# Two mixed attention layers: latent and dilated, then gated-delta and retention heads

A Trainium2 kernel in Tile, and a series of changes to it. Each change is traced through the code, then its result is given.

The first layer runs latent and dilated attention heads. The second runs retention heads and then bidirectional gated-delta heads, and an output projection with normalisation ends it. Projections load a raw weight panel into one of two `wraw` slots, split it in `split_w` into `whi` and `wlo` (two slots each), and run three matmuls per product into PSUM. In `gdn_heads` the stages of a head are generators, and `interleave` emits their steps sorted by `t0 + (t1 - t0) * (j + 0.5) / n`. The inverse and scan of head `i - 1` run beside the key, query, value and lane stages of head `i`. Semaphores are derived from the accesses to each tile, slots are handed out per tag in the order of first writes, and a slot is free again when its tile's accesses are done.

## The inputs

The reference program's inputs, by name, type and shape:

~~~text
x: float32 [1, 1024, 1024]
positions: int32 [1, 1024]
even_w_in: float32 [1, 1024, 6208]
even_q_norm: float32 [1, 768]
even_w_uq: float32 [1, 768, 1536]
even_kv_norm: float32 [1, 256]
even_w_ukv: float32 [1, 256, 2048]
even_w_out: float32 [1, 2048, 1024]
even_ln_w: float32 [1, 1024]
even_ln_b: float32 [1, 1024]
odd_w_in: float32 [1, 1024, 7200]
odd_conv_w: float32 [1, 5, 3072]
odd_a_log: float32 [1, 2, 8]
odd_dt_bias: float32 [1, 2, 8]
odd_gdn_norm: float32 [1, 128]
odd_ret_norm_w: float32 [1, 1024]
odd_ret_norm_b: float32 [1, 1024]
odd_w_out: float32 [1, 2048, 1024]
odd_ln_w: float32 [1, 1024]
odd_ln_b: float32 [1, 1024]
~~~

## The kernel

This version passes the check below. Parts that the changes do not touch are left out, as marked.

~~~python
import math
from contextlib import ExitStack
from itertools import chain
import numpy as np
import concourse.bass as bass
import concourse.tile as tile
from concourse import mybir
from concourse._compat import with_exitstack
F32 = mybir.dt.float32
F32R = mybir.dt.float32r
I32 = mybir.dt.int32
AF = mybir.ActivationFunctionType
ALU = mybir.AluOpType
AX = mybir.AxisListType
PSUM = bass.MemoryType.PSUM
DRAM = bass.MemoryType.DRAM
S = 1024
D = 1024
H = 8
KT = 8
LN_EPS = 1e-5
RMS_EPS = 1e-6
L2_EPS = 1e-6
ALPHA = 4.0 ** 0.25
NEG = -1.0e30
MLA_SCALE = 192.0 ** -0.5
DIL_SCALE = 128.0 ** -0.5
TWO_PI = 2.0 * math.pi
# ... lines 29 to 31 left out
MAGIC = 12582912.0
PI_LO = 3.1415925
def _const_common():
    p = np.arange(128)
    cols = {}
    cols["ident"] = np.eye(128)
    cols["ones"] = np.ones((128, 128))
    inv128 = (10000.0 ** (-np.arange(0, 128, 2) / 128)).astype(np.float32)
    inv64 = (10000.0 ** (-np.arange(0, 64, 2) / 64)).astype(np.float32)
    cols["f128"] = inv128[p % 64][:, None]
    cols["f64"] = inv64[p % 32][:, None]
    cols["mhalf"] = np.full((128, 1), -0.5)
    cols["sgn"] = np.where(p < 64, 1.0, -1.0)[:, None]
    return cols
# ... lines 46 to 65 left out
def _pack(cols):
    off, parts, o = {}, [], 0
    for k, v in cols.items():
        off[k] = (o, v.shape[1])
        o += v.shape[1]
        parts.append(v.astype(np.float32))
    return off, np.ascontiguousarray(np.concatenate(parts, axis=1))
def _const_odd():
    p = np.arange(128)
    c = p[None, :]
    cols = {}
    cols["lei"] = p[:, None] <= c
    cols["gei"] = p[:, None] >= c
    return {k: v.astype(float) for k, v in cols.items()}
def _const_ret():
    p = np.arange(128)
    g = 1.0 - 2.0 ** (-5.0 - np.arange(8))
    cols = {}
    rel = np.abs(p[:, None] - p[None, :])
    cols["gam"] = np.concatenate([0.125 * x ** rel for x in g], axis=1)
    cols["qd"] = np.concatenate(
        [np.where(p[:, None] < 64, x ** (p[None, :] + 1.0), x ** (128.0 - p[None, :])) for x in g], axis=1)
    cols["kd"] = np.stack([0.125 * x ** y for x in g for y in (127.0 - p, 1.0 * p)], axis=1)
    cols["hsel"] = np.stack([p // 32 % 2 == 0, p // 32 % 2 == 1], axis=1).astype(float)
    return cols
CR_OFF, CR = _pack(_const_ret())
CO_OFF, CO = _pack(_const_odd())
CE_OFF, CE = _pack(_const_even())
CC_OFF, CC = _pack(_const_common())
PV_OFF = {"cnorm": (0, 8), "conv": (8, 120), "gdn": (128, 1), "ret": (129, 16)}
DIL_RATIO = 0.65
ZE = 3
class Ker:
    def __init__(self, ctx, tc, A, dbg):
        self.ctx, self.tc, self.nc, self.A, self.dbg = ctx, tc, tc.nc, A, dbg
        self.dma_i = 0
    def pool(self, stack, name, side="left", space=None, bufs=1):
        kw = dict(name=name, bufs=bufs)
        if space is not None:
            kw["space"] = space
        else:
            kw["side"] = side
        kw["reuse_waits"] = "tile"
        return stack.enter_context(self.tc.tile_pool(**kw))
    def load(self, out, in_):
        self.nc.sync.dma_start(out=out, in_=in_)
    def load_r(self, out, in_):
        self.nc.gpsimd.dma_start(out=out, in_=in_)
    def dump(self, name, ap, src):
        if self.dbg is not None and name in self.dbg:
            self.nc.sync.dma_start(out=ap(self.dbg[name]), in_=src)
    def lo_of(self, eng, lo, src, hi):
        eng.tensor_tensor(lo, src, hi.bitcast(F32), ALU.subtract)
    def split_w(self, src, n, nm, own=None):
        nc = self.nc
        raw = self.wp.tile([128, 512], F32, tag="wraw", name="wr" + nm, bufs=2)
        self.load(raw[:, :n], src)
        P, tag, bufs = (own, "own", 1) if own else (self.wp, "w", 2)
        hi = P.tile([128, 512], F32R, tag=tag + "hi", name="wh" + nm, bufs=bufs)
        lo = P.tile([128, 512], F32R, tag=tag + "lo", name="wl" + nm, bufs=bufs)
        nc.scalar.activation(hi[:, :n], raw[:, :n], AF.Copy)
        self.lo_of(nc.gpsimd, lo[:, :n], raw[:, :n], hi[:, :n])
        return hi, lo
    def rsqrt(self, ap, n):
        p = ap.shape[0]
        self.nc.gpsimd.tensor_tensor(ap, ap, self.cc("mhalf")[:p].to_broadcast([p, n]), ALU.pow)
    def mm3(self, out, lh, ll, rh, rl, start, stop):
        mm = self.nc.tensor.matmul
        mm(out, lhsT=lh, rhs=rh, start=start, stop=False)
        mm(out, lhsT=lh, rhs=rl, start=False, stop=False)
        mm(out, lhsT=ll, rhs=rh, start=False, stop=stop)
    def acc(self, shape=(128, 512), name="acc"):
        self.accs.append(self.accs.pop(0))
        return self.accs[-1].tile(list(shape), F32, tag="acc", name=name)
    def proj(self, src, nm, xh, xl, nk, m=128):
        ps = []
        for _ in self.proj_steps(ps, src, nm, xh, xl, nk, m):
            pass
        return ps
    def proj_steps(self, ps, src, nm, xh, xl, nk, m=128):
        ps += [self.acc() for _ in range(2)]
        per = 512 // m
        for k0 in range(0, nk, per):
            k1 = min(nk, k0 + per)
            wh, wl = self.split_w(src[:, m * k0:m * k1], m * (k1 - k0), nm)
            for half in range(2):
                cs = slice(512 * half, 512 * half + 512)
                for k in range(k0, k1):
                    ks = slice(m * (k - k0), m * (k - k0) + m)
                    self.mm3(ps[half][:m], wh[:, ks], wl[:, ks], xh[:, k, cs], xl[:, k, cs], k == 0, k == nk - 1)
                if half == 0 or k1 < nk:
                    yield
    def cc(self, name):
        o, n = CC_OFF[name]
        return self.cct[:, o:o + n]
    def ce(self, name):
        o, n = CE_OFF[name]
        return self.cet[:, o:o + n]
    def co(self, name):
        o, n = CO_OFF[name]
        return self.cot[:, o:o + n]
    def rope_tables(self, posf, fcol, C, Sn, tp):
        nc = self.nc
        v = nc.vector
        ang = tp.tile([128, S], F32, tag="rt1", name="ang")
        k = tp.tile([128, S], F32, tag="rt2", name="rk")
# ... lines 172 to 182 left out
    def rope(self, ps, C, Sn, half, hi, lo, tp, eng=None):
        nc = self.nc
        cs = slice(512 * half, 512 * half + 512)
        t1 = tp.tile([128, 512], F32, tag="rp1", name="rp1", bufs=2)
        t2 = tp.tile([128, 512], F32, tag="rp2", name="rp2", bufs=1)
        nc.vector.tensor_tensor(t1, ps, C[:, cs], ALU.mult)
        nc.vector.tensor_tensor(t2[0:64], ps[64:128], Sn[64:128, cs], ALU.mult)
        nc.vector.tensor_tensor(t2[64:128], ps[0:64], Sn[0:64, cs], ALU.mult)
        nc.gpsimd.tensor_tensor(t1, t1, t2, ALU.add)
        nc.scalar.activation(hi, t1, AF.Copy)
        self.lo_of(eng or nc.gpsimd, lo, t1, hi)
    def silu2(self, ps, w2, tp):
        nc = self.nc
        nc.scalar.activation(w2, ps, AF.Tanh, scale=0.5)
        nc.vector.scalar_tensor_tensor(w2, w2, 1.0, ps, ALU.add, ALU.mult)
    def z_block(self, wz, xh, xl, w2, tp, nm):
        for _ in self.z_steps(wz, xh, xl, w2, tp, nm):
            pass
    def z_steps(self, wz, xh, xl, w2, tp, nm):
        ps = []
        yield from self.proj_steps(ps, wz, nm, xh, xl, KT)
        for half in range(2):
            self.silu2(ps[half], w2[:, 512 * half:512 * half + 512], tp)
        yield
def weave(a, b, ratio):
    due = 0.0
    for _ in a:
        due += ratio
        while due >= 1.0:
            next(b, None)
            due -= 1.0
    for _ in b:
        pass
def interleave(jobs):
    order = sorted((t0 + (t1 - t0) * (j + 0.5) / n, i) for i, (_, n, t0, t1) in enumerate(jobs) for j in range(n))
    for _, i in order:
        next(jobs[i][0], None)
    for job in jobs:
        for _ in job[0]:
            pass
def dil_qk(K, h, i, st):
    P = st["pool"]
    dst = [P.tile([128, S], F32R, tag="qk"[i] + s, name=f"d{i}{s}{h}", bufs=2) for s in "hl"]
    st["qk"[i], h] = dst
    ps = []
    yield from K.proj_steps(ps, K.A[("w_qb", "w_kb")[i]][h], f"d{i}_{h}", st["xh"], st["xl"], KT)
    for half in range(2):
        cs = slice(512 * half, 512 * half + 512)
        K.rope(ps[half], st["C"], st["Sn"], half, dst[0][:, cs], dst[1][:, cs], P)
    yield
def dil_feed(K, h, st):
    if h < st["n"]:
        for i in range(2):
            yield from dil_qk(K, h, i, st)
        w2 = st["w2", h] = st["pool"].tile([128, S], F32, tag="w2", name=f"dw2{h}", bufs=2)
        yield from K.z_steps(K.A["w_z0"][8 + h], st["xh"], st["xl"], w2, st["pool"], f"dz{h}")
def mla_gates(K, heads, P, tag, st):
    for h in heads:
        ps = []
        yield from K.proj_steps(ps, K.A["w_z0"][h], f"mz{h}", st["xh"], st["xl"], KT)
        for half in range(2):
            w2 = P.tile([128, 512], F32, tag=tag, name=f"zw2{h}", bufs=2)
            K.silu2(ps[half], w2, P)
            K.load(st["wdram"][h][:, 512 * half:512 * half + 512], w2)
        yield
def dil_head(K, h, st):
    nc, tc = K.nc, K.tc
    P = st["pool"]
    A = K.A
# ... lines 252 to 259 left out
    stat = P.tile([128, 2, 2, 8], F32, tag="stat", name=f"stat{h}", bufs=2)
    nm = P.tile([128, 2, 8], F32, tag="nm", name=f"nm{h}", bufs=2)
    pt = {}
    for fam in range(2):
        for b in range(2):
            sc = K.psS.tile([128, 4, 256], F32, tag="S", name="dsc")
            pr = P.tile([128, 4, 256], F32, tag="P", name=f"dp{h}{fam}{b}", bufs=4)
# ... lines 267 to 299 left out
    mp = K.psT.tile([128, 512], F32, tag="T", name="mp")
# ... lines 301 to 305 left out
    sg = P.tile([128, 4, 2, 2, 4], F32, tag="sg", name="sg", bufs=2)
# ... lines 307 to 309 left out
    sn = P.tile([128, 4, 2, 2], F32, tag="sn", name="sn", bufs=2)
# ... lines 311 to 315 left out
    w = P.tile([128, 6, 4, 2], F32, tag="wst", name="wst", bufs=2)
# ... lines 317 to 328 left out
    fe = P.tile([128, 4, 2, 4], F32, tag="fe", name="fe", bufs=2)
# ... lines 330 to 332 left out
    mb = K.psT.tile([128, 512], F32, tag="T", name="mb")
# ... lines 334 to 337 left out
    f1 = P.tile([128, 8], F32, tag="f1", name="f1", bufs=2)
# ... lines 339 to 342 left out
    for fam in (1, 0):
        T = [P.tile([128, 16, 128], F32R, tag="T" + s, name=f"T{fam}{s}{h}", bufs=1) for s in "hl"]
        for b in range(2):
# ... lines 346 to 350 left out
            for i in range(0, 4, 2):
                tp = K.psT.tile([128, 4, 128], F32, tag="T", name="dT")
# ... lines 353 to 364 left out
        ot = K.psS.tile([128, 4, 256], F32, tag="S", name="ot")
        if fam == 1:
            T2 = [t.rearrange("p (r a b) c -> p r a b c", r=4, a=2) for t in T]
            for rp in range(2):
# ... lines 369 to 374 left out
                u = P.tile([128, 2, 256], F32, tag="u", name="u", bufs=2)
# ... lines 376 to 399 left out
def latents(K, xh, xl, ch, cl, P, fill):
    kv = latent_part(K, xh, xl, ch, cl, P, 6, 2, 256.0)
    q = latent_part(K, xh, xl, ch, cl, P, 0, 6, 768.0)
    for _ in range(8):
        next(kv)
    for _ in range(4):
        for g in (kv, q, q):
            next(g)
    for _ in range(16):
        next(q)
    weave(q, fill, 2.0)
def latent_part(K, xh, xl, ch, cl, P, lo, n, dim):
    nc = K.nc
    rs = P.tile([128, 8], F32, tag="rs", name=f"rs{lo}", bufs=2)
    craw = [P.tile([128, S], F32, tag="craw", name=f"craw{lo + j}", bufs=6) for j in range(n)]
    sq = [P.tile([128, 512], F32, tag="sq", name=f"sq{lo}{i}", bufs=2) for i in range(2)]
    for j in range(n):
        pp = []
        yield from K.proj_steps(pp, K.A["w_c"][lo + j], f"c{lo + j}", xh, xl, KT)
        for half in range(2):
# ... lines 420 to 424 left out
            else:
                t = P.tile([128, 512], F32, tag="sqt", name="sqt", bufs=2)
# ... lines 427 to 429 left out
    ps = K.psT.tile([128, 512], F32, tag="T", name="ssq")
# ... lines 431 to 441 left out
    rb = P.tile([128, S], F32, tag="rb", name=f"rb{lo}", bufs=1)
# ... lines 443 to 453 left out
def key_rope(K, xh, xl, C, Sn, krh, krl, tp):
    nc = K.nc
    ps = K.proj(K.A["w_kr"], "kr", xh, xl, KT)
    for half in range(2):
        cs = slice(512 * half, 512 * half + 512)
        K.rope(ps[half], C, Sn, half, krh[:, cs], krl[:, cs], tp)
    for o in (32, 96):
        nc.gpsimd.memset(krl[o:o + 32, :].bitcast(F32), 0.0)
def query_ropes(K, ch, cl, C, Sn, qrdram, tp, qp):
    def finish(hp, ps):
        hl = [qp.tile([128, S], F32R, tag="qr" + s, name="qrt" + s, bufs=2) for s in "hl"]
        for half in range(2):
            cs = slice(512 * half, 512 * half + 512)
            K.rope(ps[half], C, Sn, half, hl[0][:, cs], hl[1][:, cs], tp, K.nc.vector)
        for i in range(2):
            K.nc.gpsimd.dma_start(out=qrdram[hp, i], in_=hl[i].bitcast(F32))
# ... lines 470 to 479 left out
def mla_values(K, p, st):
    nc = K.nc
    P, ch, cl = st["pool"], st["ch"], st["cl"]
    v = [P.tile([128, 8, 256], F32R, tag="v" + s, name=f"mv{s}{p}", bufs=2) for s in "hl"]
# ... lines 484 to 495 left out
def mla_feed(K, h, st, hd):
    nc = K.nc
    P, A = st["pool"], K.A
    ch, cl = st["ch"], st["cl"]
    q = [P.tile([128, S], F32R, tag="q" + s, name=f"mq{s}{h}", bufs=2) for s in "hl"]
    k = [P.tile([128, S], F32R, tag="k" + s, name=f"mk{s}{h}", bufs=2) for s in "hl"]
    qr = P.tile([128, S], F32R, tag="qr", name=f"mqr{h}", bufs=2)
# ... lines 503 to 506 left out
    w2 = P.tile([128, S], F32, tag="w2", name=f"mw2{h}", bufs=2)
# ... lines 508 to 525 left out
def mla_scores(K, t, st, hd):
    nc = K.nc
    P = st["pool2"]
# ... lines 529 to 531 left out
    sc = K.psS.tile([128, S], F32, tag="S", name="msc")
# ... lines 533 to 540 left out
    m = P.tile([128, 4], F32, tag="m", name="mm", bufs=4)
    nc.vector.reduce_max(m[:, 0:1], sc, axis=AX.X)
    nc.vector.tensor_scalar(m[:, 1:2], m[:, 0:1], -MLA_SCALE, None, ALU.mult)
    p = P.tile([128, S], F32, tag="P", name="mp", bufs=3)
# ... lines 545 to 548 left out
def mla_heads(K, NM, st, hd):
    nc = K.nc
    P = st["pool"]
    pr, Ts, mo = {}, {}, {}
    N = 8 * NM
    pr[0] = mla_scores(K, 0, st, hd[0])
    feed = vals = iter(())
    P = st["pool2"]
    pmo = K.accs.pop()
    for n in range(N + 2):
# ... lines 559 to 561 left out
        if n >= 2:
            p = n // 2 - 1
            ph, pt = p // 4, p % 4
            if n % 2 == 0:
                mo[p] = pmo.tile([128, 256], F32, tag="acc", name="mo")
            T = Ts[p]
# ... lines 568 to 584 left out
        if n % 2 == 0:
            Ts[n // 2] = [[P.tile([128, 4, 256], F32R, tag="T" + s, name=f"mT{s}", bufs=2) for s in "hl"]
                          for _ in range(2)]
        a = n % 2
        for hf in range(2):
            tp = K.psT.tile([128, 4, 128], F32, tag="T", name="mTp")
# ... lines 591 to 601 left out
def out_proj(K, ydram, w_out, xsrc, lnw, lnb, order, stack, xT=None, dst=None):
    nc = K.nc
    P = K.pool(stack, "op", side="right")
    wb = [P.tile([128, D], F32, name="ln" + s) for s in "wb"]
    for th in range(2):
        hs = [P.tile([128, D], F32, tag="h", name=f"h{th}{i}", bufs=5) for i in range(4)]
        yt = {}
        for c in range(2):
            cs = slice(512 * c, 512 * c + 512)
            acc = [K.psG.tile([128, 512], F32, tag="G", name="opg") for _ in range(2)] + [K.acc([128, 512], "opa") for _ in range(2)]
            for n, kt in enumerate(order):
                if c == 0:
                    raw = P.tile([128, 512], F32, tag="yraw", name="yraw", bufs=3)
                    K.load(raw, ydram[kt][:, 512 * th:512 * th + 512])
                    yh = P.tile([128, 512], F32R, tag="yh", name="yh", bufs=16)
                    yl = P.tile([128, 512], F32R, tag="yl", name="yl", bufs=16)
# ... lines 618 to 633 left out
        for i in (2, 3, 0, 1):
            h = hs[i]
            stt = P.tile([128, 2, 6], F32, tag="bns", name="bns", bufs=2)
            for c in range(2):
                nc.vector.bn_stats(stt[:, c], h[:, 512 * c:512 * c + 512])
            mv = P.tile([128, 2], F32, tag="mv", name="mv", bufs=2)
# ... lines 640 to 647 left out
            if xT is not None:
                for j in range(2):
                    tp = K.psT.tile([128, 4, 128], F32, tag="T", name="oT")
# ... lines 651 to 655 left out
def gates(K, xh, xl, G, stack):
    nc = K.nc
    v, act = nc.vector, nc.scalar.activation
    P = K.pool(stack, "gat", side="right")
    raw = P.tile([128, S], F32, name="baraw")
# ... lines 661 to 663 left out
    ba = P.tile([128, 8, 64], F32, name="ba")
    tp = K.psT.tile([128, 8, 64], F32, tag="T", name="baT")
# ... lines 666 to 668 left out
    vec = P.tile([128, 2, 16], F32, name="gvec")
# ... lines 670 to 674 left out
    bt = P.tile([128, 8, 16], F32, name="bt")
# ... lines 676 to 679 left out
    u = P.tile([128, 8, 16], F32, name="gu")
    e = P.tile([128, 8, 16], F32, name="ge")
    t = P.tile([128, 8, 16], F32, name="gt")
    s = P.tile([128, 8, 16], F32, name="gs")
# ... lines 684 to 698 left out
    g = P.tile([128, 128], F32, name="gg")
    for d in range(2):
        v.tensor_scalar(order(g)[:, :, d], e[:, :, 8 * d:8 * d + 8], -1.0, None, ALU.mult)
    ps = K.psT.tile([128, 512], F32, tag="T", name="gcp")
    gv = g.rearrange("p (h d t) -> p d h t", h=8, d=2)
    for d, m in ((0, "lei"), (1, "gei")):
        nc.tensor.matmul(ps[:, 64 * d:64 * d + 64], lhsT=K.co(m), rhs=gv[:, d], start=True, stop=True)
    nc.tensor.matmul(ps[:, 128:256], lhsT=K.cc("ones"), rhs=g, start=True, stop=True)
    gc = G["gc"]
    v.tensor_copy(gc.rearrange("p (h d t) -> p d h t", h=8, d=2), ps[:, 0:128].rearrange("p (d h t) -> p d h t", d=2, h=8))
    gl = P.tile([128, 128], F32, name="gl")
    v.tensor_copy(gl, ps[:, 128:256])
    act(G["egl"], gl, AF.Exp)
    act(G["egc"], gc, AF.Exp)
    v.tensor_scalar(G["negc"], G["egc"], -1.0, None, ALU.mult)
    v.tensor_tensor(gl, gl, gc, ALU.subtract)
    act(G["bdk"], gl, AF.Exp)
    v.tensor_tensor(G["bdk"], G["bdk"], G["beta"], ALU.mult)
    tp = K.psT.tile([128, 512], F32, tag="T", name="gcT")
    nc.tensor.transpose(tp[:, 0:128], gc, K.cc("ident"))
    gr = P.tile([128, 128], F32, name="gcr")
    act(gr, tp[:, 0:128], AF.Copy)
    K.load(G["gcd"], gr)
def conv_silu(K, P, blk, xh, xl, nm, res):
    nc = K.nc
    cin = P.tile([128, S + 4], F32, tag="cin", name="cin" + nm, bufs=2)
    nc.gpsimd.memset(cin[:, 0:2], 0.0)
    nc.gpsimd.memset(cin[:, S + 2:S + 4], 0.0)
    ps = []
    yield from K.proj_steps(ps, K.A["w_qkv"][blk], nm, xh, xl, KT)
    for half in range(2):
        nc.scalar.activation(cin[:, 2 + 512 * half:2 + 512 * half + 512], ps[half], AF.Copy)
    acc = P.tile([128, S], F32, tag="cacc", name="cacc" + nm, bufs=1)
    cw = lambda j: K.pv["conv"][:, 5 * blk + j:5 * blk + j + 1]
    for half in range(2):
        o = 512 * half
        a, b = acc[:, o:o + 512], P.tile([128, 512], F32, tag="ctap", name="ctap" + nm, bufs=1)
        nc.scalar.activation(a, cin[:, o:o + 512], AF.Copy, scale=cw(0))
        nc.scalar.activation(b, cin[:, o + 1:o + 513], AF.Copy, scale=cw(1))
        nc.gpsimd.tensor_tensor(a, a, b, ALU.add)
        for j in range(2, 5):
            nc.vector.scalar_tensor_tensor(a, cin[:, o + j:o + j + 512], cw(j), a, ALU.mult, ALU.add)
    th = cin[:, :S]
    nc.scalar.activation(th, acc, AF.Tanh, scale=0.5)
    nc.vector.scalar_tensor_tensor(acc, th, 1.0, acc, ALU.add, ALU.mult)
    res += [acc, th]
    yield
def to_tokens(K, src, dst, scale=1.0):
    nc = K.nc
    for j in range(2):
        tp = K.psT.tile([128, 4, 128], F32, tag="T", name="tT")
        for e in range(4):
            c = 512 * j + 128 * e
            nc.tensor.transpose(tp[:, e], src[:, c:c + 128], K.cc("ident"))
        nc.scalar.activation(dst[:, 4 * j:4 * j + 4], tp, AF.Copy, scale=scale)
        yield
def to_channels(K, src, dst):
    nc = K.nc
    for j in range(2):
        tp = K.psT.tile([128, 4, 128], F32, tag="T", name="cT")
        for e in range(4):
            nc.tensor.transpose(tp[:, e], src[:, 4 * j + e], K.cc("ident"))
        nc.scalar.activation(dst[:, 512 * j:512 * j + 512], tp.rearrange("p a b -> p (a b)"), AF.Copy)
        yield
def token_sumsq(K, P, src, rs):
    jk = P.tile([128, 128], F32, tag="jk", name="jk", bufs=2)
    for t in range(8):
        K.nc.scalar.activation(jk, src[:, t], AF.Square, accum_out=rs[:, t:t + 1])
def rows8(rs):
    return rs.rearrange("p (t o) -> p t o", o=1).to_broadcast([128, rs.shape[1], 128])
def unit_rows(K, P, tk, scale):
    v = K.nc.vector
    rs = P.tile([128, 8], F32, tag="rs", name="rs", bufs=2)
    token_sumsq(K, P, tk, rs)
    v.tensor_scalar(rs, rs, 4.0 * L2_EPS, None, ALU.add)
    K.rsqrt(rs, 8)
    if scale != 1.0:
        v.tensor_scalar(rs, rs, scale, None, ALU.mult)
    v.tensor_tensor(tk, tk, rows8(rs), ALU.mult)
def gdn_col(st, h):
    G = st["G"]
    return lambda n, d, t: G[n][:, 16 * h + 8 * d + t:16 * h + 8 * d + t + 1]
def gdn_pre(K, h, st):
    nc = K.nc
    P, G = st["pool"], st["G"]
    v, act = nc.vector, nc.scalar.activation
    col = gdn_col(st, h)
    AT = P.tile([128, 2, 8, 128], F32, tag="AT", name=f"AT{h}", bufs=2)
    qg = P.tile([128, 2, S], F32, tag="qg", name=f"qg{h}", bufs=2)
    st["AT", h], st["qg", h] = AT, qg
    for d in range(2):
        Dm = P.tile([128, 8, 128], F32, tag="D", name=f"D{h}", bufs=1)
        u = 16 * h + 8 * d
        K.load(Dm.rearrange("p t c -> p (t c)"),
               G["gcd"][u:u + 8, :].rearrange("(o u) c -> o (u c)", o=1).to_broadcast([128, 1024]))
        act(qg[:, d], Dm.rearrange("p t c -> p (t c)"), AF.Exp)
        for t in range(8):
            v.tensor_scalar(Dm[:, t], Dm[:, t], col("gc", d, t), 0.0, ALU.subtract, ALU.min)
        act(Dm, Dm, AF.Exp)
        nc.gpsimd.tensor_tensor(AT[:, d], Dm, K.co(("lei", "gei")[d]).rearrange("p (o c) -> p o c", o=1)
                                .to_broadcast([128, 8, 128]), ALU.mult)
        yield
def gdn_keys(K, h, st):
    nc = K.nc
    P = st["pool"]
    v, mm = nc.vector, nc.tensor.matmul
    col = gdn_col(st, h)
    kT = P.tile([128, S], F32, tag="kT", name=f"kT{h}", bufs=2)
    kt = P.tile([128, 8, 128], F32, tag="kt", name=f"kt{h}", bufs=2)
    st["kT", h], st["kt", h] = kT, kt
    r = []
    yield from conv_silu(K, P, 8 + h, st["xh"], st["xl"], f"g1_{h}", r)
    yield from to_tokens(K, r[0], kt)
    unit_rows(K, P, kt, 1.0)
    yield
    yield from to_channels(K, kt, kT)
    NP = P.tile([128, 2, 8, 128], F32, tag="NP", name=f"NP{h}", bufs=2)
    st["NP", h] = NP
    for j in range(2):
        gp = K.psT.tile([128, 4, 128], F32, tag="T", name="gp")
        for e in range(4):
            c = slice(512 * j + 128 * e, 512 * j + 128 * e + 128)
            mm(gp[:, e], lhsT=kT[:, c], rhs=kT[:, c], start=True, stop=True)
        for d in range(2):
            for e in range(4):
                t = 4 * j + e
                v.scalar_tensor_tensor(NP[:, d, t], gp[:, e], col("nbeta", d, t), st["AT", h][:, d, t],
                                       ALU.mult, ALU.mult)
        yield
def gdn_queries(K, h, st):
    nc = K.nc
    P = st["pool"]
    v, mm = nc.vector, nc.tensor.matmul
    AT, qg, kT = st["AT", h], st["qg", h], st["kT", h]
    r = []
    yield from conv_silu(K, P, h, st["xh"], st["xl"], f"g0_{h}", r)
    tk = r[1].rearrange("p (t c) -> p t c", c=128)
    yield from to_tokens(K, r[0], tk)
    unit_rows(K, P, tk, 128.0 ** -0.5)
    yield
    qT = r[0]
    yield from to_channels(K, tk, qT)
    for j in range(2):
        ap = K.psT.tile([128, 4, 128], F32, tag="T", name="ap")
        for e in range(4):
            c = slice(512 * j + 128 * e, 512 * j + 128 * e + 128)
            mm(ap[:, e], lhsT=kT[:, c], rhs=qT[:, c], start=True, stop=True)
        for d in range(2):
            ts = slice(4 * j, 4 * j + 4)
            v.tensor_tensor(AT[:, d, ts], ap, AT[:, d, ts], ALU.mult)
        yield
    for d in range(2):
        nc.gpsimd.tensor_tensor(qg[:, d], qg[:, d], qT, ALU.mult)
    yield
def gdn_values(K, h, st):
    P = st["pool"]
    vt = st["vt", h] = P.tile([128, 8, 128], F32, tag="vt", name=f"vt{h}", bufs=2)
    r = []
    yield from conv_silu(K, P, 16 + h, st["xh"], st["xl"], f"g2_{h}", r)
    yield from to_tokens(K, r[0], vt, 0.5)
def gdn_gate(K, h, st):
    w2 = st["w2", h] = st["pool"].tile([128, S], F32, tag="w2", name=f"gw2{h}", bufs=1)
    yield from K.z_steps(K.A["w_z1"][h], st["xh"], st["xl"], w2, st["pool"], f"gz{h}")
def gdn_lanes(K, h, st):
    nc = K.nc
    P = st["pool"]
    v, act = nc.vector, nc.scalar.activation
    NP = st["NP", h]
    cx = P.tile([128, 8, 32], F32, tag="cx", name="cx", bufs=1)
    cb = P.tile([128, 8, 32], F32, tag="cb", name="cb", bufs=1)
    ld = K.ldram[h % 2]
    for b in range(4):
        r = slice(32 * b, 32 * b + 32)
        act(cx[r], NP[r, 1, :, r], AF.Copy)
    v.transpose(cb.rearrange("p t c -> p (t c)"), cx.rearrange("p t c -> p (t c)"))
    for b in range(4):
        r = slice(32 * b, 32 * b + 32)
        K.load(ld[0, 16 * b:16 * b + 8].rearrange("u s c -> s u c"), NP[r, 0, :, r])
        K.load(ld[0, 16 * b + 8:16 * b + 16].rearrange("u s c -> s u c"), cb[r])
    L = P.tile([64, 32, 32], F32, tag="L", name="L", bufs=1)
    K.load(L, ld[0])
    yield
    tmp = P.tile([64, 256], F32, tag="Lt", name="Lt", bufs=1)
    for j in range(30, 0, -1):
        n = 31 - j
        tv = tmp[:, 0:j * n].rearrange("p (a b) -> p a b", b=n)
        v.tensor_tensor(tv, L[:, 0:j, j:j + 1].to_broadcast([64, j, n]),
                        L[:, j:j + 1, j + 1:32].to_broadcast([64, j, n]), ALU.mult)
        v.tensor_tensor(L[:, 0:j, j + 1:32], L[:, 0:j, j + 1:32], tv, ALU.add)
        if j % 2 == 0:
            yield
    v.memset(L.rearrange("p a b -> p (a b)")[:, 0:1024:33], 1.0)
    X = P.tile([128, 2, 8, 32], F32, tag="iX", name="iX", bufs=1)
    K.load(ld[1], L)
    for b in range(4):
        K.load(X[32 * b:32 * b + 32].rearrange("s d t c -> s (d t) c"),
               ld[1, 16 * b:16 * b + 16].rearrange("u s c -> s u c"))
    Y = P.tile([128, 2, 8, 32], F32, tag="iY", name="iY", bufs=1)
    v.transpose(Y.rearrange("p d t c -> p (d t c)"), X.rearrange("p d t c -> p (d t c)"))
    st["lanes", h] = X, Y
    yield
def gdn_inverse(K, h, st):
    nc = K.nc
    P = st["pool"]
    v, act, mm = nc.vector, nc.scalar.activation, nc.tensor.matmul
    NP = st["NP", h]
    X, Y = st["lanes", h]
    U = (X[:, 0], Y[:, 1])
    T = (Y[:, 0], X[:, 1])
    blk = lambda b: slice(32 * b, 32 * b + 32)
    pairs = (((0, 1), (2, 3)), ((1, 0), (3, 2)))
    tpair = ((0, 1), (3, 2))
    q = K.psT.tile([128, 8, 32], F32, tag="T", name="iq")
    for d in range(2):
        for f, g in pairs[d]:
            for t in range(8):
                mm(q[blk(g), t], lhsT=NP[blk(f), d, t, blk(g)], rhs=T[d][blk(f), t], start=True, stop=True,
                   tile_position=(32 * f, 32 * g))
    Q = P.tile([128, 8, 32], F32, tag="iQ", name="iQ", bufs=1)
    act(Q, q, AF.Copy)
    yield
    r = K.psT.tile([128, 8, 32], F32, tag="T", name="ir")
    r2 = K.psT.tile([128, 8, 32], F32, tag="T", name="ir2")
    for d in range(2):
        for f, g in pairs[d]:
            for t in range(8):
                mm(r[blk(f), t], lhsT=Q[blk(g), t], rhs=U[d][blk(g), t], start=True, stop=True,
                   tile_position=(32 * g, 32 * f))
    for d in range(2):
        f, g = tpair[d]
        for t in range(8):
            mm(r2[blk(g), t], lhsT=U[d][blk(g), t], rhs=Q[blk(g), t], start=True, stop=True,
               tile_position=(32 * g, 32 * g))
    TA = P.tile([128, 8, 64], F32, tag="TA", name="TA", bufs=1)
    for d in range(2):
        for b in range(4):
            v.tensor_copy(NP[blk(b), d, :, blk(b)], U[d][blk(b)])
        f, g = tpair[d]
        lf, lg = (0, 32) if d == 0 else (32, 0)
        v.tensor_copy(TA[blk(f), :, lf:lf + 32], T[d][blk(f)])
        v.tensor_copy(TA[blk(g), :, lg:lg + 32], T[d][blk(g)])
        nc.gpsimd.memset(TA[blk(f), :, lg:lg + 32], 0.0)
        for f, g in pairs[d]:
            act(NP[blk(f), d, :, blk(g)], r[blk(f)], AF.Copy)
        f, g = tpair[d]
        act(TA[blk(g), :, lf:lf + 32], r2[blk(g)], AF.Copy)
    yield
    hb = lambda x: slice(64 * x, 64 * x + 64)
    q = K.psT.tile([128, 8, 64], F32, tag="T", name="iq2")
    for d in range(2):
        f, g = d, 1 - d
        for t in range(8):
            mm(q[hb(g), t], lhsT=NP[hb(f), d, t, hb(g)], rhs=TA[hb(f), t], start=True, stop=True,
               tile_position=(64 * f, 64 * g))
    Q = P.tile([128, 8, 64], F32, tag="iQ", name="iQ2", bufs=1)
    act(Q, q, AF.Copy)
    yield
    r = K.psT.tile([128, 8, 64], F32, tag="T", name="ir3")
    for d in range(2):
        f, g = d, 1 - d
        for t in range(8):
            mm(r[hb(f), t], lhsT=Q[hb(g), t], rhs=NP[hb(g), d, t, hb(g)], start=True, stop=True,
               tile_position=(64 * g, 64 * f))
    for d in range(2):
        f, g = d, 1 - d
        act(NP[hb(f), d, :, hb(g)], r[hb(f)], AF.Copy)
    yield
def gdn_scan(K, h, st):
    nc = K.nc
    P = st["pool"]
    v, act, mm = nc.vector, nc.scalar.activation, nc.tensor.matmul
    col = gdn_col(st, h)
    kT, kt, vt, NP, AT, qg = (st[n, h] for n in ("kT", "kt", "vt", "NP", "AT", "qg"))
    O = K.psO.tile([128, 8, 128], F32, tag="O", name="O")
    Sst = [None, None]
    def out(i, d, t, lhsT, rhs, last):
        mm(O[:, t], lhsT=lhsT, rhs=rhs, start=(i == 0), stop=(i == 7 and last), skip_group_check=True)
    for i in range(8):
        step = []
        for d in range(2):
            t = i if d == 0 else 7 - i
            c = slice(128 * t, 128 * t + 128)
            ps = K.psC.tile([128, 3, 128], F32, tag=f"c{d}", name=f"ps{d}")
            X = vt[:, t]
            if i:
                mm(ps[:, 0], lhsT=kT[:, c], rhs=Sst[d], start=True, stop=True)
                X = P.tile([128, 128], F32, tag="X", name="X", bufs=2)
# ... lines 986 to 992 left out
        for d, t, c, ps, X in step:
            mm(ps[:, 1], lhsT=NP[:, d, t], rhs=X, start=True, stop=True)
            vn = P.tile([128, 2, 128], F32, tag="vn", name="vn", bufs=3)
# ... lines 996 to 1000 left out
        for (d, t, c, ps, X), vn in zip(step, vns):
            if i < 7:
                mm(ps[:, 2], lhsT=kt[:, t], rhs=vn[:, 1], start=True, stop=True)
                Sn = P.tile([128, 128], F32, tag="S", name="S", bufs=4)
# ... lines 1005 to 1009 left out
        for (d, t, c, ps, X), vn in zip(step, vns):
            out(i, d, t, AT[:, d, t], vn[:, 0], True)
        yield
    rs = P.tile([128, 8], F32, tag="rs", name="rs", bufs=2)
# ... lines 1014 to 1022 left out
    for j in range(2):
        tp = K.psT.tile([128, 4, 128], F32, tag="T", name="yT")
# ... lines 1025 to 1030 left out
def gdn_heads(K, n, st):
    for i in range(n + 1):
        jobs = []
        if i < n:
            jobs += [(gdn_pre(K, i, st), 2, 0.0, 0.1), (gdn_keys(K, i, st), 11, 0.0, 0.42),
                     (gdn_lanes(K, i, st), 17, 0.45, 0.95), (gdn_queries(K, i, st), 12, 0.36, 0.78),
                     (gdn_values(K, i, st), 6, 0.74, 1.0)]
        if i:
            jobs += [(gdn_gate(K, i - 1, st), 4, 0.2, 0.4),
                     (chain(gdn_inverse(K, i - 1, st), gdn_scan(K, i - 1, st)), 30, 0.08, 0.97)]
        interleave(jobs)
def rope_f32(K, ps, C, Sn, half, dst, tp):
    nc = K.nc
    cs = slice(512 * half, 512 * half + 512)
    t2 = tp.tile([128, 512], F32, tag="rp2", name="rp2", bufs=1)
    nc.vector.tensor_tensor(dst, ps, C[:, cs], ALU.mult)
    nc.vector.tensor_tensor(t2[0:64], ps[64:128], Sn[64:128, cs], ALU.mult)
    nc.vector.tensor_tensor(t2[64:128], ps[0:64], Sn[0:64, cs], ALU.mult)
    nc.gpsimd.tensor_tensor(dst, dst, t2, ALU.add)
def ret_pair(K, hp, st):
    nc = K.nc
    P, A, xh, xl, C, Sn = st["pool"], K.A, st["xh"], st["xl"], st["C"], st["Sn"]
    v, act, mm = nc.vector, nc.scalar.activation, nc.tensor.matmul
    cr = lambda n: st["cr"][:, CR_OFF[n][0]:CR_OFF[n][0] + CR_OFF[n][1]]
    qT = P.tile([128, S], F32, tag="qT", name=f"rq{hp}", bufs=1)
    kT = P.tile([128, S], F32, tag="kT", name=f"rk{hp}", bufs=1)
    for dst, w in ((qT, "w_qd"), (kT, "w_kd")):
        ps = K.proj(A[w][hp], f"{w}{hp}", xh, xl, KT)
        for half in range(2):
            rope_f32(K, ps[half], C, Sn, half, dst[:, 512 * half:512 * half + 512], P)
    kt = P.tile([128, 8, 128], F32, tag="ktok", name=f"rkt{hp}", bufs=1)
    for _ in to_tokens(K, kT, kt):
        pass
    for e in range(2):
        h = 2 * hp + e
        g = 1.0 - 2.0 ** (-5.0 - h)
        vc = P.tile([128, S], F32, tag="vc", name=f"rvc{h}", bufs=1)
# ... lines 1068 to 1070 left out
        vt = P.tile([128, 8, 128], F32, tag="vt", name=f"rvt{h}", bufs=1)
        for _ in to_tokens(K, vc, vt):
            pass
        kz = P.tile([128, S], F32, tag="kz", name=f"kz{h}", bufs=1)
        v.tensor_scalar(kz, kT, cr("hsel")[:, e:e + 1], None, ALU.mult)
        qs = P.tile([128, 8, 128], F32, tag="qs", name=f"qs{h}", bufs=1)
# ... lines 1077 to 1082 left out
        kf = P.tile([128, 8, 2, 2, 32], F32, tag="kf", name=f"kf{h}", bufs=1)
# ... lines 1084 to 1086 left out
        ST = P.tile([128, 8, 128], F32, tag="ST", name=f"ST{h}", bufs=1)
        nc.gpsimd.memset(ST[0:64, 0], 0.0)
        nc.gpsimd.memset(ST[64:128, 7], 0.0)
        kv = [K.psG.tile([128, 4, 128], F32, tag="G", name="kv") for _ in range(2)]
# ... lines 1091 to 1101 left out
        W = P.tile([128, 8, 128], F32, tag="W", name=f"rW{h}", bufs=1)
        gm = cr("gam")[:, 128 * h:128 * h + 128].rearrange("p (o c) -> p o c", o=1).to_broadcast([128, 4, 128])
        for j in range(2):
            ap = K.psG.tile([128, 4, 128], F32, tag="G", name="rap")
# ... lines 1106 to 1109 left out
        on = P.tile([128, 8, 128], F32, tag="on", name=f"on{h}", bufs=1)
        mv = P.tile([128, 8, 2], F32, tag="mv", name=f"rmv{h}", bufs=2)
        for j in range(2):
            op = K.psG.tile([128, 4, 128], F32, tag="G", name="rop")
# ... lines 1114 to 1117 left out
            for i in range(4):
                bs = P.tile([128, 6], F32, tag="bs", name="rbs", bufs=4)
# ... lines 1120 to 1127 left out
        w2 = P.tile([128, S], F32, tag="w2", name=f"rw2{h}", bufs=1)
        K.z_block(A["w_z1"][8 + h], xh, xl, w2, P, f"rz{h}")
        for j in range(2):
            tp = K.psT.tile([128, 4, 128], F32, tag="T", name="ryT")
# ... lines 1132 to 1134 left out
            t = P.tile([128, 512], F32, tag="yt", name="ryt", bufs=2)
# ... lines 1136 to 1138 left out
def v_dil(K, xh, xl, vdram, P, before):
    nc = K.nc
    def weights(b):
        hi = P.tile([128, 8, 256], F32R, tag="hi", name=f"vhi{b}", bufs=2)
        lo = P.tile([128, 8, 256], F32R, tag="lo", name=f"vlo{b}", bufs=2)
        src = K.A["w_vb"][b].rearrange("p (k n) -> p k n", k=8)
        for k in range(0, 8, 4):
            ks = slice(k, k + 4)
            raw = P.tile([128, 4, 256], F32, tag="raw", name=f"vraw{b}", bufs=3)
            K.load(raw, src[:, ks])
            nc.scalar.activation(hi[:, ks], raw, AF.Copy)
            K.lo_of(nc.gpsimd if b else nc.vector, lo[:, ks], raw, hi[:, ks])
        return hi, lo
    def tokens(t):
        ts = slice(128 * t, 128 * t + 128)
        raw = P.tile([128, 8, 128], F32, tag="xr", name=f"xr{t}", bufs=4)
        K.load(raw, K.A["xT"][t].rearrange("p (k c) -> p k c", k=8))
        nc.scalar.activation(xh[:, :, ts], raw, AF.Copy)
        K.lo_of(nc.vector, xl[:, :, ts], raw, xh[:, :, ts])
    w = [weights(0)]
    for b in range(4):
# ... lines 1160 to 1166 left out
        for t in range(8):
# ... lines 1168 to 1175 left out
            o = P.tile([128, 2, 2, 128], F32R, tag="o", name="vo", bufs=3)
# ... lines 1177 to 1181 left out
def body(ctx: ExitStack, tc: tile.TileContext, A, out, dbg=None, stop=None):
    nc = tc.nc
    K = Ker(ctx, tc, A, dbg)
# ... lines 1185 to 1190 left out
    dp = ctx.enter_context(tc.tile_pool(name="dram", bufs=1, space=DRAM))
    vdram = dp.tile([S, 2 * D], F32, name="vd")
    ydram = dp.tile([16, 128, S], F32, name="yd")
    wdram = dp.tile([8, 128, S], F32, name="wd")
    qrdram = dp.tile([4, 2, 128, S], F32, name="qrd")
    tdram = K.tdram = dp.tile([2, 128, S], F32, name="td")
    K.cct = base.tile([128, CC.shape[1]], F32, name="cct")
    pvt = base.tile([128, A["pv"].shape[1]], F32, name="pvt")
# ... lines 1199 to 1208 left out
    xh = xp.tile([128, KT, S], F32R, name="xh")
    xl = xp.tile([128, KT, S], F32R, name="xl")
    tst = ExitStack()
    tpool = K.pool(tst, "tpool")
    K.cet = tpool.tile([128, CE.shape[1]], F32, name="cet")
    C = tpool.tile([128, S], F32, name="C128")
    Sn = tpool.tile([128, S], F32, name="S128")
    with ExitStack() as ini:
        ip = K.pool(ini, "ip", side="right")
        def before(b):
            if b == 1:
                K.load(K.cct, A["cc"])
                K.load(pvt, A["pv"])
                pi = ip.tile([128, S], I32, name="pi")
                posf = K.posf = ip.tile([128, S], F32, name="posf")
# ... lines 1224 to 1227 left out
            elif b == 2:
                tb = [ip.tile([128, S], F32, tag="tb", name=f"tb{i}", bufs=2) for i in range(2)]
# ... lines 1230 to 1233 left out
    with ExitStack() as dst:
        P = K.pool(dst, "dil", side="right")
        vs = P.tile([128, 9, 256], F32R, name="vs")
        vp = P.tile([128, 4, 2, 256], F32R, name="vpm")
# ... lines 1238 to 1248 left out
    if stop and stop[0] == "dil":
        o = base.tile([128, S], F32, name="dbgo")
# ... lines 1251 to 1256 left out
    NM = H if not (stop and stop[0] == "mla") else stop[1]
    with ExitStack() as cst:
        cp = K.pool(cst, "cp", side="right")
        ch = cp.tile([128, KT, S], F32R, name="ch")
        cl = cp.tile([128, KT, S], F32R, name="cl")
        krh = cp.tile([128, S], F32R, name="krh")
        krl = cp.tile([128, S], F32R, name="krl")
# ... lines 1264 to 1268 left out
        C6 = tq.tile([128, S], F32, name="C6")
        S6 = tq.tile([128, S], F32, name="S6")
# ... lines 1271 to 1273 left out
        with ExitStack() as lst:
            P = K.pool(lst, "lat", side="right")
# ... lines 1276 to 1278 left out
        P = K.pool(mst, "mla")
# ... lines 1280 to 1291 left out
    if stop and stop[0] == "mla":
        o = base.tile([128, S], F32, name="dbgo")
# ... lines 1294 to 1299 left out
def odd_layer(K, ctx, A, out, dp, base, stop, ydram):
# ... lines 1301 to 1303 left out
    x1dram = dp.tile([S, D], F32, name="x1d")
    xp = K.pool(ctx, "xp1")
    x1h = xp.tile([128, KT, S], F32R, name="x1h")
    x1l = xp.tile([128, KT, S], F32R, name="x1l")
    if ydram is None:
        with ExitStack() as ini:
            ip = K.pool(ini, "ip", side="right")
            pi = ip.tile([128, S], I32, name="pi")
            K.load(pi, A["pos"].to_broadcast([128, S]))
            posf = ip.tile([128, S], F32, name="posf")
            nc.vector.tensor_copy(posf, pi)
            tb = [ip.tile([128, S], F32, tag="tb", name=f"tb{i}", bufs=2) for i in range(2)]
# ... lines 1316 to 1318 left out
            for kt in range(KT):
                raw = ip.tile([128, S], F32, tag="xr", name=f"xr{kt}", bufs=3)
# ... lines 1321 to 1323 left out
            for t in range(8):
                raw = ip.tile([128, S], F32, tag="xr", name=f"xs{t}", bufs=3)
# ... lines 1326 to 1331 left out
    if stop and stop[0] == "even":
        o = base.tile([128, S], F32, name="dbgo")
# ... lines 1334 to 1338 left out
    K.cot = gp.tile([128, CO.shape[1]], F32, name="cot")
    K.load(K.cot, A["co"])
    K.g05 = gp.tile([128, 1], F32, name="g05")
    nc.vector.tensor_scalar(K.g05, K.pv["gdn"], 0.5, None, ALU.mult)
    K.rwb = gp.tile([128, 16], F32, name="rwb")
    nc.vector.tensor_scalar(K.rwb, K.pv["ret"], 0.5, None, ALU.mult)
    G = {n: gp.tile([128, 128], F32, name="G" + n) for n in ("beta", "nbeta", "gc", "egl", "egc", "negc", "bdk")}
    G["gcd"] = dp.tile([128, 128], F32, name="gcd")
    K.ldram = [dp.tile([2, 64, 32, 32], F32, name=f"ld{i}") for i in range(2)]
    y1dram = dp.tile([16, 128, S], F32, name="y1d")
    with ExitStack() as g1:
        gates(K, x1h, x1l, G, g1)
    with ExitStack() as g3:
        P = K.pool(g3, "ret", side="right")
        cr = P.tile([128, CR.shape[1]], F32, name="cr")
        K.load(cr, A["cr"])
        C6 = P.tile([128, S], F32, name="C6o")
        S6 = P.tile([128, S], F32, name="S6o")
# ... lines 1357 to 1361 left out
    if stop and stop[0] == "ret":
        o = base.tile([128, S], F32, name="dbgo")
# ... lines 1364 to 1368 left out
    with ExitStack() as g2:
        K.psC = K.pool(g2, "psC", space=PSUM, bufs=1)
        K.psO = K.pool(g2, "psO", space=PSUM, bufs=1)
        P = K.pool(g2, "gdn", side="right")
        st = dict(pool=P, G=G, xh=x1h, xl=x1l, ydram=y1dram)
        gdn_heads(K, H if not (stop and stop[0] == "gdn") else stop[1], st)
    if stop and stop[0] == "gdn":
        o = base.tile([128, S], F32, name="dbgo")
# ... lines 1377 to 1380 left out
    with ExitStack() as ost:
        K.psG = K.pool(ost, "psG3", space=PSUM, bufs=4)
        out_proj(K, y1dram, A["w_out1"], x1dram, A["lnw1"], A["lnb1"], list(range(8, 16)) + list(range(8)), ost, dst=out)
def _panel(w, nk):
    n = w.shape[1]
    return w.reshape(nk, 128, n).transpose(1, 0, 2).reshape(128, nk * n)
def _blocks(w, nk, n):
    return np.stack([_panel(w[:, i:i + n], nk) for i in range(0, w.shape[1], n)])
def prepare(inp):
    a = {k: np.asarray(v) for k, v in inp.items()}
    P = {}
# ... lines 1392 to 1439 left out
def kernel(**inputs):
# ... lines 1441 to 1444 left out
    for name, a in prepare(inputs).items():
        arrays[f"in_{name}"] = a
        args[name] = nc.dram_tensor(f"in_{name}", a.shape, mybir.dt.from_np(a.dtype), kind="ExternalInput").ap()
    out = nc.dram_tensor("out_0", (S, D), F32, kind="ExternalOutput").ap()
# ... lines 1449 to 1453 left out
~~~

## The check

Each version is built for the chip and then run in the instruction-level simulator with its race detector on. The run must end, and the outputs must be finite and agree with the reference within bounds. A version can fail by a data race (a PSUM bank conflict among them), a semaphore race, a deadlock, NaN or inf, wrong values, a read of memory that it has not written, or a refusal by the build. The simulator fills memory that was never written with NaN and refuses most reads of bytes that still belong to an earlier tile. Tile gives a tile its slot at its first write; tiles of one tag take their slots in the order in which the code first writes them, while other ready work may be reordered; a deadlock over slots is found when the kernel is built.

## Change 1, to the kernel above

~~~diff
--- before.py
+++ after.py
@@ -98,7 +98,7 @@
 class Ker:
     def __init__(self, ctx, tc, A, dbg):
         self.ctx, self.tc, self.nc, self.A, self.dbg = ctx, tc, tc.nc, A, dbg
-        self.dma_i = 0
+        self.load_w = self.nc.sync.dma_start
     def pool(self, stack, name, side="left", space=None, bufs=1):
         kw = dict(name=name, bufs=bufs)
         if space is not None:
@@ -116,10 +116,13 @@
             self.nc.sync.dma_start(out=ap(self.dbg[name]), in_=src)
     def lo_of(self, eng, lo, src, hi):
         eng.tensor_tensor(lo, src, hi.bitcast(F32), ALU.subtract)
-    def split_w(self, src, n, nm, own=None):
+    def fetch_w(self, src, n, nm):
+        raw = self.wp.tile([128, 512], F32, tag="wraw", name="wr" + nm, bufs=2)
+        self.load_w(out=raw[:, :n], in_=src)
+        return raw
+    def split_w(self, src, n, nm, own=None, raw=None):
         nc = self.nc
-        raw = self.wp.tile([128, 512], F32, tag="wraw", name="wr" + nm, bufs=2)
-        self.load(raw[:, :n], src)
+        raw = raw or self.fetch_w(src, n, nm)
         P, tag, bufs = (own, "own", 1) if own else (self.wp, "w", 2)
         hi = P.tile([128, 512], F32R, tag=tag + "hi", name="wh" + nm, bufs=bufs)
         lo = P.tile([128, 512], F32R, tag=tag + "lo", name="wl" + nm, bufs=bufs)
@@ -142,12 +145,18 @@
         for _ in self.proj_steps(ps, src, nm, xh, xl, nk, m):
             pass
         return ps
-    def proj_steps(self, ps, src, nm, xh, xl, nk, m=128):
+    def proj_steps(self, ps, src, nm, xh, xl, nk, m=128, early=False):
+        per = 512 // m
+        raw = {}
+        if early:
+            for k0 in range(0, nk, per):
+                k1 = min(nk, k0 + per)
+                raw[k0] = self.fetch_w(src[:, m * k0:m * k1], m * (k1 - k0), nm)
+            yield
         ps += [self.acc() for _ in range(2)]
-        per = 512 // m
         for k0 in range(0, nk, per):
             k1 = min(nk, k0 + per)
-            wh, wl = self.split_w(src[:, m * k0:m * k1], m * (k1 - k0), nm)
+            wh, wl = self.split_w(src[:, m * k0:m * k1], m * (k1 - k0), nm, raw=raw.get(k0))
             for half in range(2):
                 cs = slice(512 * half, 512 * half + 512)
                 for k in range(k0, k1):
@@ -198,9 +207,9 @@
     def z_block(self, wz, xh, xl, w2, tp, nm):
         for _ in self.z_steps(wz, xh, xl, w2, tp, nm):
             pass
-    def z_steps(self, wz, xh, xl, w2, tp, nm):
+    def z_steps(self, wz, xh, xl, w2, tp, nm, early=False):
         ps = []
-        yield from self.proj_steps(ps, wz, nm, xh, xl, KT)
+        yield from self.proj_steps(ps, wz, nm, xh, xl, KT, early=early)
         for half in range(2):
             self.silu2(ps[half], w2[:, 512 * half:512 * half + 512], tp)
         yield
@@ -213,13 +222,14 @@
             due -= 1.0
     for _ in b:
         pass
-def interleave(jobs):
+def interleave(jobs, keep=None):
     order = sorted((t0 + (t1 - t0) * (j + 0.5) / n, i) for i, (_, n, t0, t1) in enumerate(jobs) for j in range(n))
     for _, i in order:
         next(jobs[i][0], None)
     for job in jobs:
-        for _ in job[0]:
-            pass
+        if job[0] is not keep:
+            for _ in job[0]:
+                pass
 def dil_qk(K, h, i, st):
     P = st["pool"]
     dst = [P.tile([128, S], F32R, tag="qk"[i] + s, name=f"d{i}{s}{h}", bufs=2) for s in "hl"]
@@ -721,11 +731,11 @@
     K.load(G["gcd"], gr)
 def conv_silu(K, P, blk, xh, xl, nm, res):
     nc = K.nc
+    ps = []
+    yield from K.proj_steps(ps, K.A["w_qkv"][blk], nm, xh, xl, KT, early=True)
     cin = P.tile([128, S + 4], F32, tag="cin", name="cin" + nm, bufs=2)
     nc.gpsimd.memset(cin[:, 0:2], 0.0)
     nc.gpsimd.memset(cin[:, S + 2:S + 4], 0.0)
-    ps = []
-    yield from K.proj_steps(ps, K.A["w_qkv"][blk], nm, xh, xl, KT)
     for half in range(2):
         nc.scalar.activation(cin[:, 2 + 512 * half:2 + 512 * half + 512], ps[half], AF.Copy)
     acc = P.tile([128, S], F32, tag="cacc", name="cacc" + nm, bufs=1)
@@ -858,7 +868,7 @@
     yield from to_tokens(K, r[0], vt, 0.5)
 def gdn_gate(K, h, st):
     w2 = st["w2", h] = st["pool"].tile([128, S], F32, tag="w2", name=f"gw2{h}", bufs=1)
-    yield from K.z_steps(K.A["w_z1"][h], st["xh"], st["xl"], w2, st["pool"], f"gz{h}")
+    yield from K.z_steps(K.A["w_z1"][h], st["xh"], st["xl"], w2, st["pool"], f"gz{h}", early=True)
 def gdn_lanes(K, h, st):
     nc = K.nc
     P = st["pool"]
@@ -917,8 +927,8 @@
     Q = P.tile([128, 8, 32], F32, tag="iQ", name="iQ", bufs=1)
     act(Q, q, AF.Copy)
     yield
-    r = K.psT.tile([128, 8, 32], F32, tag="T", name="ir")
-    r2 = K.psT.tile([128, 8, 32], F32, tag="T", name="ir2")
+    r = K.psC.tile([128, 8, 32], F32, tag="c1", name="ir")
+    r2 = K.psC.tile([128, 8, 32], F32, tag="c0", name="ir2")
     for d in range(2):
         for f, g in pairs[d]:
             for t in range(8):
@@ -944,7 +954,7 @@
         act(TA[blk(g), :, lf:lf + 32], r2[blk(g)], AF.Copy)
     yield
     hb = lambda x: slice(64 * x, 64 * x + 64)
-    q = K.psT.tile([128, 8, 64], F32, tag="T", name="iq2")
+    q = K.psC.tile([128, 8, 64], F32, tag="c1", name="iq2")
     for d in range(2):
         f, g = d, 1 - d
         for t in range(8):
@@ -1029,16 +1039,23 @@
         yield
     K.load(st["ydram"][h], w2)
 def gdn_heads(K, n, st):
+    keys = gdn_keys(K, 0, st)
+    next(keys)
     for i in range(n + 1):
         jobs = []
         if i < n:
-            jobs += [(gdn_pre(K, i, st), 2, 0.0, 0.1), (gdn_keys(K, i, st), 11, 0.0, 0.42),
-                     (gdn_lanes(K, i, st), 17, 0.45, 0.95), (gdn_queries(K, i, st), 12, 0.36, 0.78),
-                     (gdn_values(K, i, st), 6, 0.74, 1.0)]
+            jobs += [(gdn_pre(K, i, st), 2, 0.0, 0.1), (keys, 11, 0.0, 0.42)]
+            queries, values = gdn_queries(K, i, st), gdn_values(K, i, st)
+            jobs += [(queries, 1, 0.25, 0.25), (queries, 12, 0.38, 0.78), (values, 1, 0.66, 0.66), (values, 6, 0.7, 1.0),
+                     (gdn_lanes(K, i, st), 17, 0.45, 0.95)]
+        if i + 1 < n:
+            keys = gdn_keys(K, i + 1, st)
+            jobs.append((keys, 1, 0.95, 0.95))
         if i:
-            jobs += [(gdn_gate(K, i - 1, st), 4, 0.2, 0.4),
+            gate = gdn_gate(K, i - 1, st)
+            jobs += [(gate, 1, 0.1, 0.1), (gate, 4, 0.2, 0.4),
                      (chain(gdn_inverse(K, i - 1, st), gdn_scan(K, i - 1, st)), 30, 0.08, 0.97)]
-        interleave(jobs)
+        interleave(jobs, keep=keys)
 def rope_f32(K, ps, C, Sn, half, dst, tp):
     nc = K.nc
     cs = slice(512 * half, 512 * half + 512)
~~~

The change fetches both weight panels of some projections one step early, carries the next head's `gdn_keys` across `interleave` calls, and moves three `gdn_inverse` tiles to `psC`. Two things are to be checked: whether the two `wraw` slots are always released to early fetches in the order of first writes, and whether every step of `keys` runs before its results are read, given `keep`.

In the order that `interleave` sorts, keys split their panels at 0.019 and 0.095. The gate fetches at 0.1 and splits at 0.225 and 0.325. Queries fetch at 0.25 and split at 0.397 and 0.463; values fetch at 0.66 and split at 0.725 and 0.825; the next keys fetch at 0.95. Fetches and splits therefore name the panels in one order, and `raw.get(k0)` picks the right one. Only at 0.25 is a slot still held, by the gate's second panel. Its split needs that loaded panel and the next `whi` and `wlo`, nothing of the queries, so the slot comes free.

`gdn_keys` has 12 steps: fetch 1, projection 3, convolution 1, `to_tokens` 2, `unit_rows` 1, `to_channels` 2, `NP` 2. One runs beforehand and the job lists 11, ending at 0.401. `gdn_lanes` takes `NP` at 0.465 and the queries' matmuls read `kT` from 0.697. `keep` leaves undrained the next head's generator or, for the last head, one whose steps are all done.

`chain` starts the scan after the inverse, whose `c0` and `c1` tiles are read in the step that writes them.

Verdict: it passes the check.

Result: the version passed the check.

## Change 2, to the kernel above

~~~diff
--- before.py
+++ after.py
@@ -908,26 +908,26 @@
     blk = lambda b: slice(32 * b, 32 * b + 32)
     pairs = (((0, 1), (2, 3)), ((1, 0), (3, 2)))
     tpair = ((0, 1), (3, 2))
-    q = K.psT.tile([128, 8, 32], F32, tag="T", name="iq")
+    q = K.psT.tile([128, 2, 8, 32], F32, tag="T", name="iq")
     for d in range(2):
         for f, g in pairs[d]:
             for t in range(8):
-                mm(q[blk(g), t], lhsT=NP[blk(f), d, t, blk(g)], rhs=T[d][blk(f), t], start=True, stop=True,
+                mm(q[blk(g), d, t], lhsT=NP[blk(f), d, t, blk(g)], rhs=T[d][blk(f), t], start=True, stop=True,
                    tile_position=(32 * f, 32 * g))
-    Q = P.tile([128, 8, 32], F32, tag="iQ", name="iQ", bufs=1)
+    Q = P.tile([128, 2, 8, 32], F32, tag="iQ", name="iQ", bufs=1)
     act(Q, q, AF.Copy)
     yield
-    r = K.psT.tile([128, 8, 32], F32, tag="T", name="ir")
-    r2 = K.psT.tile([128, 8, 32], F32, tag="T", name="ir2")
+    r = K.psT.tile([128, 2, 8, 32], F32, tag="T", name="ir")
+    r2 = K.psT.tile([128, 2, 8, 32], F32, tag="T", name="ir2")
     for d in range(2):
         for f, g in pairs[d]:
             for t in range(8):
-                mm(r[blk(f), t], lhsT=Q[blk(g), t], rhs=U[d][blk(g), t], start=True, stop=True,
+                mm(r[blk(f), d, t], lhsT=Q[blk(g), d, t], rhs=U[d][blk(g), t], start=True, stop=True,
                    tile_position=(32 * g, 32 * f))
     for d in range(2):
         f, g = tpair[d]
         for t in range(8):
-            mm(r2[blk(g), t], lhsT=U[d][blk(g), t], rhs=Q[blk(g), t], start=True, stop=True,
+            mm(r2[blk(g), d, t], lhsT=U[d][blk(g), t], rhs=Q[blk(g), d, t], start=True, stop=True,
                tile_position=(32 * g, 32 * g))
     TA = P.tile([128, 8, 64], F32, tag="TA", name="TA", bufs=1)
     for d in range(2):
@@ -939,9 +939,9 @@
         v.tensor_copy(TA[blk(g), :, lg:lg + 32], T[d][blk(g)])
         nc.gpsimd.memset(TA[blk(f), :, lg:lg + 32], 0.0)
         for f, g in pairs[d]:
-            act(NP[blk(f), d, :, blk(g)], r[blk(f)], AF.Copy)
+            act(NP[blk(f), d, :, blk(g)], r[blk(f), d], AF.Copy)
         f, g = tpair[d]
-        act(TA[blk(g), :, lf:lf + 32], r2[blk(g)], AF.Copy)
+        act(TA[blk(g), :, lf:lf + 32], r2[blk(g), d], AF.Copy)
     yield
     hb = lambda x: slice(64 * x, 64 * x + 64)
     q = K.psT.tile([128, 8, 64], F32, tag="T", name="iq2")
~~~

The change gives `q`, `Q`, `r` and `r2` in the first stages of `gdn_inverse` a direction axis, so that each `d` has its own columns. Two things are to be checked: whether the matmuls write every element of `q` that `act(Q, q, AF.Copy)` reads, and whether each later read of `Q`, `r` and `r2` takes the block and `d` that were computed for it.

`pairs[0]` is `((0, 1), (2, 3))`, so for `d` = 0 `g` is 1 and 3, and the matmuls write partitions 32–63 and 96–127 of `q[:, 0]`. `pairs[1]` gives `g` = 0 and 2, so `q[:, 1]` is written on partitions 0–31 and 64–95. Each block gets 256 of its 512 columns. `act(Q, q, AF.Copy)` reads 128 partitions by 512 columns, so half of what it reads has no writer. For head 0, the last `T` tiles first written before `iq` are the two `tT` of `gdn_values`, [128, 4, 128] each. Such a tile, like `cT`, `gp` and `ap` before it, covers all 2 KiB of a slot, so the unwritten half of `iq` still belongs to an earlier tile, such as a `tT`.

The later reads do match. `r` is written and read at `r[blk(f), d]` over the same `pairs[d]`. `r2` uses `g` = 1 for `d` = 0 and `g` = 2 for `d` = 1, and both blocks of `Q` come from written columns.

No later matmul takes the stale half of `Q`, so a chip would compute the same values. The simulator refuses the copy itself.

Verdict: it reads memory that it has not written, or goes out of bounds.

Result: the version read memory that it had not written, or went out of bounds.

~~~text
RuntimeError: Attempt to read data for psum tensor iq_15863 (id: 724) accessed memory that's potentially conflicting with
  - tT_15775 (line 749, id: 720)
~~~

## Change 3, on top of change 1

~~~diff
--- before.py
+++ after.py
@@ -927,8 +927,8 @@
     Q = P.tile([128, 8, 32], F32, tag="iQ", name="iQ", bufs=1)
     act(Q, q, AF.Copy)
     yield
-    r = K.psC.tile([128, 8, 32], F32, tag="c1", name="ir")
-    r2 = K.psC.tile([128, 8, 32], F32, tag="c0", name="ir2")
+    r = K.psT.tile([128, 8, 32], F32, tag="T", name="ir")
+    r2 = K.psT.tile([128, 8, 32], F32, tag="T", name="ir2")
     for d in range(2):
         for f, g in pairs[d]:
             for t in range(8):
@@ -954,7 +954,7 @@
         act(TA[blk(g), :, lf:lf + 32], r2[blk(g)], AF.Copy)
     yield
     hb = lambda x: slice(64 * x, 64 * x + 64)
-    q = K.psC.tile([128, 8, 64], F32, tag="c1", name="iq2")
+    q = K.psT.tile([128, 8, 64], F32, tag="T", name="iq2")
     for d in range(2):
         f, g = d, 1 - d
         for t in range(8):
~~~

The change returns `ir`, `ir2` and `iq2` in `gdn_inverse` from the `psC` tags `c0` and `c1` to tag `T` of `psT`, keeping the early weight fetches. Two things are to be checked: whether `psT` can hold `ir` and `ir2` together while interleaved jobs also take `T` slots, and whether the early `wraw` fetches still get slots in order of first writes.

`ir` and `ir2` are adjacent first writes of tag `T`, and both are read by `act` before that step's `yield`. `tT`, `cT`, `gp` and `ap` of the other jobs are likewise written and read between two `yield` lines, so in code order none is live inside the inverse step. The copies of `r` into `NP` depend on `r`'s matmuls and on `iq`'s earlier reads of `NP`; none reads `ir2` or `TA`. `ir` can drain whether or not `ir2` has a slot, so the pair closes no circle. `iq2` follows after the reads of both.

For `wraw`, `gdn_gate` still passes `early=True`. Its fetch is at 0.1, after the keys' splits at 0.019 and 0.095, and its splits are at 0.225 and 0.325. The queries fetch at 0.25 and split at 0.397 and 0.463. First writes of `wraw`, `whi` and `wlo` all run gate, gate, queries, queries. The queries' second load waits for the split at 0.325, which needs only the gate's loaded panel and the next `whi` and `wlo`. Values fetch at 0.66 and the next keys at 0.95, after the preceding splits.

Verdict: it passes the check.

Result: the version passed the check.

## Change 4, on top of change 3

~~~diff
--- before.py
+++ after.py
@@ -868,7 +868,7 @@
     yield from to_tokens(K, r[0], vt, 0.5)
 def gdn_gate(K, h, st):
     w2 = st["w2", h] = st["pool"].tile([128, S], F32, tag="w2", name=f"gw2{h}", bufs=1)
-    yield from K.z_steps(K.A["w_z1"][h], st["xh"], st["xl"], w2, st["pool"], f"gz{h}", early=True)
+    yield from K.z_steps(K.A["w_z1"][h], st["xh"], st["xl"], w2, st["pool"], f"gz{h}")
 def gdn_lanes(K, h, st):
     nc = K.nc
     P = st["pool"]
@@ -918,7 +918,7 @@
     blk = lambda b: slice(32 * b, 32 * b + 32)
     pairs = (((0, 1), (2, 3)), ((1, 0), (3, 2)))
     tpair = ((0, 1), (3, 2))
-    q = K.psT.tile([128, 8, 32], F32, tag="T", name="iq")
+    q = K.psC.tile([128, 8, 32], F32, tag="c0", name="iq")
     for d in range(2):
         for f, g in pairs[d]:
             for t in range(8):
~~~

The change drops the early weight fetch from `gdn_gate`, leaving its schedule in `gdn_heads` as it was, and moves `iq` to tag `c0` of `psC`. Two things are to be checked: whether `iq` and the `ps0` tiles of `gdn_scan` can follow each other in the one `c0` slot, and whether the first-write orders of `wraw`, `whi` and `wlo` across `gdn_gate` and `gdn_queries` can all be met.

Tag `c0` of `psC` has one slot. `iq` is written and read by `act(Q, q, AF.Copy)` before the first `yield` of `gdn_inverse`. `chain` starts `gdn_scan`, and with it `ps0`, only after the inverse ends, and `interleave` drains the chain before the next head's inverse. The one slot passes on in that order.

With `i` = 1, the gate of head 0 splits its first panel at 0.1 and runs that panel's second half at 0.225. At 0.25 the queries of head 1 fetch both panels, `g0_1`. At 0.275 the gate calls `split_w` for its second panel, which now fetches inside. The queries split at 0.397 and 0.463. First writes of `wraw` thus run gate, `g0_1`, `g0_1`, gate; those of `whi` and `wlo` run gate, gate, `g0_1`, `g0_1`.

The two `g0_1` panels fill both `wraw` slots. The gate's second load needs one of them. A `g0_1` panel is released only after its `whi` and `wlo` are written, and these must follow the gate's second `whi` and `wlo`. Those read the panel that is still waiting for a slot, so the circle is closed.

Verdict: it deadlocks.

Result: the version deadlocked.

~~~text
DeadlockException: Deadlock detected!
Tile wrgz0_16145 (needed by I-16146, InstDMACopy from kernel.py::121) is waiting for a slot of tag 'wraw' of pool 'base' (bufs=2); all of that tag's slots are held by wrg0_1_16133, wrg0_1_16135.
Tile cing1_2_16948 (needed by I-16949, InstMemset from kernel.py::737) is waiting for a slot of tag 'cin' of pool 'gdn' (bufs=2); all of that tag's slots are held by cing0_1_16358, cing2_1_16649.
Tile D3_17711 (needed by I-17712, InstDMACopy from kernel.py::111) is waiting for a slot of tag 'D' of pool 'gdn' (bufs=1); all of that tag's slots are held by D3_17686.
Tile qg3_17685 (needed by I-17688, InstActivation from kernel.py::804) is waiting for a slot of tag 'qg' of pool 'gdn' (bufs=2); all of that tag's slots are held by qg1_15823, qg2_16754.
[cut]
~~~
